# A change to a kernel

A Trainium2 kernel in Tile. Each change is traced through the code before it is run; then its result is given, and at the end why.

## The inputs

From the reference program:

~~~python
D_MODEL = 1024
BATCH = 1
SEQ = 512
DEPTH = 1
D_RNN = D_MODEL
RNN_BLOCKS = 8
RNN_BLOCK_W = D_RNN // RNN_BLOCKS
CONV_RNN = 4
RG_LRU_C = 8.0
DIFF_HEADS = 4
DIFF_HEAD_DIM = 64
DIFF_QK = DIFF_HEADS * 2 * DIFF_HEAD_DIM
DIFF_WIDTH = DIFF_HEADS * 2 * DIFF_HEAD_DIM
FOX_HEADS = 8
FOX_HEAD_DIM = 64
FOX_WIDTH = FOX_HEADS * FOX_HEAD_DIM
N_BUCKETS = 32
MAX_EXACT = N_BUCKETS // 2
MAX_DISTANCE = 128
Q_BLOCK = 128
D_FF = ((8 * D_MODEL // 3 + 127) // 128) * 128
CONV_FFN = 3
N_BRANCH = 3
EPS = 1e-6
IN_WIDTHS = (D_RNN, D_RNN, DIFF_QK, DIFF_QK, DIFF_WIDTH, FOX_WIDTH, FOX_WIDTH, FOX_WIDTH, FOX_HEADS, N_BRANCH * D_MODEL)
N_IN = int(sum(IN_WIDTHS))
IN_SPLITS = tuple(int(v) for v in np.cumsum(IN_WIDTHS)[:-1])
kernel_name = "hybrid_rglru_diffattn_fox_gated_trunk"
~~~

The reference program's inputs, by name, type and shape:

~~~text
x: float32 [1, 512, 1024]
norm1_g: float32 [1, 1024]
w_in: float32 [1, 1024, 8200]
rnn_conv_w: float32 [1, 4, 1024]
rnn_conv_b: float32 [1, 1024]
rg_w_r: float32 [1, 8, 128, 128]
rg_b_r: float32 [1, 1024]
rg_w_i: float32 [1, 8, 128, 128]
rg_b_i: float32 [1, 1024]
rg_a: float32 [1, 1024]
diff_lq1: float32 [1, 64]
diff_lk1: float32 [1, 64]
diff_lq2: float32 [1, 64]
diff_lk2: float32 [1, 64]
diff_subln_g: float32 [1, 128]
rel_bias: float32 [32, 4]
fox_b_f: float32 [1, 8]
gate_b: float32 [1, 3, 1024]
w_br_rnn: float32 [1, 1024, 1024]
w_br_diff: float32 [1, 512, 1024]
w_br_fox: float32 [1, 512, 1024]
w_out: float32 [1, 1024, 1024]
norm2_g: float32 [1, 1024]
ffn_up: float32 [1, 1024, 5632]
ffn_conv_w: float32 [1, 3, 5632]
ffn_conv_b: float32 [1, 5632]
ffn_down: float32 [1, 2816, 1024]
final_g: float32 [1024]
~~~

## The kernel

This version passes the check below. Parts that the changes do not touch are left out, as marked.

~~~python
from contextlib import ExitStack
import numpy as np
import concourse.bass as bass
import concourse.tile as tile
from concourse import bacc, mybir
from concourse.bass_utils import run_bass_kernel_spmd
from concourse.masks import make_identity
F32 = mybir.dt.float32
F32R = mybir.dt.float32r
AF = mybir.ActivationFunctionType
ALU = mybir.AluOpType
ADD, SUB, MUL, MAX = ALU.add, ALU.subtract, ALU.mult, ALU.max
S = 512
D = 1024
KD = D // 128
NT = S // 128
DFF = 2816
# ... lines 18 to 23 stand in the diff
COLS = [("g1", 8), ("cw", 32), ("cb", 8), ("br", 8), ("bi", 8), ("ra", 8), ("gb", 24),
        ("g2", 8), ("fw", 132), ("fb", 44), ("sg", 1)]
COFF = {}
_o = 0
for _n, _w in COLS:
    COFF[_n] = _o
    _o += _w
NCOL = _o
ROFF = {"fbf": 0, "lam": 8}
NROW = 264
T_XR, T_GR, T_DQ, T_DK, T_FQ, T_FK, T_GT = 0, 8, 16, 20, 24, 28, 32
def build(ctx, tc, A, out):
# ... lines 36 to 49 stand in the diff
        return psa.tile([128, 512], F32, name=name, tag="at")
    def small(shape, name):
        return sm.tile(shape, F32, name=name, tag=name)
    def mm(ps, a, b, start, stop):
        PE.matmul(ps, a, b, start=start, stop=stop)
    def mm3(ps, pairs):
        n = len(pairs) * 3
        j = 0
        for (ah, al, bh, bl) in pairs:
            for (a, b) in ((al, bh), (ah, bl), (ah, bh)):
                mm(ps, a, b, j == 0, j == n - 1)
                j += 1
    def load_w(ap, n):
        raw = wpool.tile([128, 1056], F32, name="wr", tag="wr")
        hi = wpool.tile([128, 1056], F32R, name="wh", tag="wh", bufs=2)
        lo = wpool.tile([128, 1056], F32R, name="wl", tag="wl", bufs=2)
        nc.sync.dma_start(raw[:, :n], ap)
# ... lines 67 to 90 stand in the diff
        V.tensor_scalar(den, y, 2.0, None, op0=ADD)
        V.reciprocal(den, den)
        z = small(shape, name + "z")
        V.tensor_mul(z, y, den)
        z2 = small(shape, name + "q")
        V.tensor_mul(z2, z, z)
        p = small(shape, name + "p")
        V.tensor_scalar(p, z2, 2.0 / 15, 2.0 / 13, op0=MUL, op1=ADD)
        for c in (11, 9, 7, 5, 3, 1):
            V.tensor_mul(p, p, z2)
            V.tensor_scalar(p, p, 2.0 / c, None, op0=ADD)
        V.tensor_mul(dst, p, z)
    cols = const.tile([128, NCOL], F32, name="cols")
    SC.dma_start(cols, A["cols"])
    rows = const.tile([128, NROW], F32, name="rows")
    def col(n, j, w=1):
        return cols[:, COFF[n] + j:COFF[n] + j + w]
    xraw = [pg("xraw") for _ in range(KD)]
    for k in range(KD):
        nc.sync.dma_start(xraw[k], A["xT"][:, k, :])
    xh, xl = [], []
    for k in range(KD):
        h = pg("xh", F32R)
        l = pg("xl", F32R)
        SC.activation(h, xraw[k], AF.Copy, scale=col("g1", k))
        V.scalar_tensor_tensor(l, xraw[k], col("g1", k), h, op0=MUL, op1=SUB)
        xh.append(h)
        xl.append(l)
    ss1 = const.tile([128, 2, NT], F32, name="ss1")
    for t in range(NT):
        for hf in range(2):
            xt = pg("xt")
            SC.dma_start(xt, A["x"][128 * t:128 * (t + 1), 512 * hf:512 * (hf + 1)])
            SC.activation(xt, xt, AF.Square, accum_out=ss1[:, hf, t:t + 1])
    ssum = small([128, NT], "ssum")
    V.tensor_add(ssum, ss1[:, 0, :], ss1[:, 1, :])
    rs1c = rsqrt_col(ssum, NT, "rs1", 1.0 / D)
    rs1 = const.tile([128, NT], F32, name="rs1")
    V.tensor_copy(rs1, rs1c)
    ident = const.tile([128, 128], F32, name="ident")
    make_identity(nc, ident)
# ... lines 132 to 135 left out
    mask = const.tile([128, 128], F32, name="mask")
    SC.dma_start(mask, A["mask"])
    flip = const.tile([128, 128], F32, name="flip")
    SC.dma_start(flip, A["flip"])
    SC.dma_start(rows, A["rows"].partition_broadcast(128))
# ... lines 141 to 145 left out
    V.tensor_copy(rsx.rearrange("p (t c) -> p t c", t=NT), rs1.unsqueeze(2).broadcast_to([128, NT, 128]))
    rsb = const.tile([128, 512], F32, name="rsb")
    psr = abank("psr")
    for t in range(NT):
        PE.transpose(psr[:, 128 * t:128 * (t + 1)], rsx[:, 128 * t:128 * (t + 1)], ident)
    SC.copy(rsb, psr)
    bps = abank("bps")
    PE.matmul(bps[0:4, :], relb, oh, start=True, stop=True)
# ... lines 154 to 156 left out
    V.memset(bneg, NEG)
    bdr = dram.tile([4, 640], F32, name="bdr")
    SC.dma_start(bdr[:, 0:512], bsb)
    SC.dma_start(bdr[:, 512:640], bneg)
    slabs = []
    dvh = [None] * NT
    dvl = [None] * NT
    fv = [[None, None] for _ in range(NT)]
    flog = const.tile([128, NT, 8], F32, name="flog")
    def vchunk(ap, ntile, kper, n, evac):
        pst = [bank("psv") for _ in range(NT)]
        for w in range(ntile):
            hi, lo = load_w(ap[w], kper * n)
            for kk in range(kper):
                k = w * kper + kk
                wh = hi[:, kk * n:(kk + 1) * n]
                wl = lo[:, kk * n:(kk + 1) * n]
                for t in range(NT):
                    ts_ = slice(128 * t, 128 * (t + 1))
                    for j, (a, b) in enumerate(((xl[k], wh), (xh[k], wl), (xh[k], wh))):
# ... lines 177 to 182 stand in the diff
        SC.activation(h, ps, AF.Copy, scale=rs1[:, t:t + 1])
        V.scalar_tensor_tensor(l, ps, rs1[:, t:t + 1], h, op0=MUL, op1=SUB)
        dvh[t], dvl[t] = h, l
    def ev_fv(g):
        def ev(t, ps):
            p = pg("fv", F32R)
            pv = p.rearrange("p (u x d) -> p u x d", u=2, x=4)
            src = ps[:, 0:256].rearrange("p (u x d) -> p u x d", u=2, x=2)
            for x in range(2):
                h = pv[:, :, 3 * x, :]
                l = pv[:, :, 1 + x, :]
                SC.activation(h, src[:, :, x, :], AF.Copy, scale=rs1[:, t:t + 1])
                V.scalar_tensor_tensor(l, src[:, :, x, :], rs1[:, t:t + 1], h, op0=MUL, op1=SUB)
            fv[t][g] = p
            if g == 1:
                V.scalar_tensor_tensor(flog[:, t, :], ps[:, 256:264], rs1[:, t:t + 1],
# ... lines 199 to 206 stand in the diff
        hk = pg("hk")
        SC.dma_start(hk, bass.AP(base.tensor, base.offset, [[1, 128], [1, 512]]))
        pb = abank("psj")
        PE.matmul(pb, flip, hk, start=True, stop=True)
        SC.copy(tl, pb)
        slabs.append(tl)
    lamw = rows[:, ROFF["lam"]:ROFF["lam"] + 256].rearrange("p (a b) -> p a b", a=4)
    lamp = pg("lamp")[:, 0:128].rearrange("p (a b) -> p a b", a=2)
    V.tensor_mul(lamp, lamw[:, 0::2, :], lamw[:, 1::2, :])
    lams = small([128, 2], "lams")
    V.tensor_reduce(lams, lamp, axis=mybir.AxisListType.X, op=ADD)
    lame = small([128, 2], "lame")
    SC.activation(lame, lams, AF.Exp)
# ... lines 220 to 246 stand in the diff
    rex = small([128, 8], "rex")
    SC.activation(rex, rab, AF.Exp, scale=-1.0)
    sp = const.tile([128, 8], F32, name="sp")
    log1p_exp_neg(sp, rex, [128, 8], "ra")
    rmx = small([128, 8], "rmx")
    V.tensor_scalar(rmx, ra, -1.0, 0.0, op0=MUL, op1=MAX)
    V.tensor_add(sp, sp, rmx)
    sp4 = const.tile([128, 8], F32, name="sp4")
    nsp4 = const.tile([128, 8], F32, name="nsp4")
    V.tensor_scalar(sp4, sp, 4.0, None, op0=MUL)
    V.tensor_scalar(nsp4, sp, -4.0, None, op0=MUL)
    hb = const.tile([128, 40], F32, name="hb")
    V.tensor_scalar(hb[:, 0:16], cols[:, COFF["br"]:COFF["br"] + 16], 0.5, None, op0=MUL)
    V.tensor_scalar(hb[:, 16:40], col("gb", 0, 24), 0.5, None, op0=MUL)
    sg8 = const.tile([128, 1], F32, name="sg8")
# ... lines 262 to 267 stand in the diff
        mm3(ps, [(hi[:, 128 * k:128 * (k + 1)], lo[:, 128 * k:128 * (k + 1)], xh[k], xl[k]) for k in range(KD)])
        return ps
# ... lines 270 to 299 stand in the diff
        qk[key, "k"] = (kd, kl)
    def scores(key, m, i):
        qs = qk[key, "q"]
        kd, kl = qk[key, "k"]
        n = 128 * (i + 1)
        a = slice(64 * m, 64 * (m + 1))
        ps = abank("pss")
        mm(ps[:, :n], qs[m][a, 128 * i:n], kl[a, :n], True, False)
        mm(ps[:, :n], qs[m][:, 128 * i:n], kd[m][:, :n], False, True)
        return ps
    def transposed(ws, j):
# ... lines 311 to 318 stand in the diff
    def diff_head(h, res):
        ws = []
        for i in range(NT):
            n = 128 * (i + 1)
            p = []
            nm = small([128, 2], "nm")
            mx = small([128, 2], "mx")
# ... lines 326 to 332 stand in the diff
            V.tensor_scalar(nm, mx, -1.0, None, op0=MUL)
            for m in range(2):
                SC.activation(p[m][:, :n], p[m][:, :n], AF.Exp, bias=nm[:, m:m + 1], accum_out=sm_[:, m:m + 1])
            rc = small([128, 2], "rc")
            V.reciprocal(rc, sm_)
            V.tensor_mul(rc[:, 1:2], rc[:, 1:2], nlam)
            V.tensor_scalar(p[0][:, :n], p[0][:, :n], rc[:, 0:1], None, op0=MUL)
# ... lines 340 to 345 stand in the diff
            yield
        po = abank("pso")
        hs = slice(128 * h, 128 * (h + 1))
        for j in range(NT):
            wh, wl = wt[j]
# ... lines 351 to 369 stand in the diff
        V.tensor_mul(v, v, y)
        V.tensor_scalar(v, v, -0.5, 1.5, op0=MUL, op1=ADD)
        V.tensor_mul(v, v, y)
# ... lines 373 to 428 stand in the diff
    def rnn_x(c):
        rgw = pg("rgw")[:, 0:256]
        nc.sync.dma_start(rgw, A["rg_t"][c])
        rh = pg("rgh", F32R)[:, 0:256]
        rl = pg("rgl", F32R)[:, 0:256]
        SC.copy(rh, rgw)
        G.tensor_sub(rl, rgw, rh)
        psx = proj(T_XR + c, "psx")
        xs = pg("xs")
        V.tensor_mul(xs, psx, rsb)
        xc = pg("xc")
        SC.activation(xc, xs, AF.Identity, scale=col("cw", 3 * 8 + c), bias=col("cb", c))
        for j in (2, 1, 0):
            s = 3 - j
            V.scalar_tensor_tensor(xc[:, s:], xs[:, :512 - s], col("cw", j * 8 + c), xc[:, s:], op0=MUL, op1=ADD)
        ch = pg("ch", F32R)
        cl = pg("cl", F32R)
        SC.copy(ch, xc)
        G.tensor_sub(cl, xc, ch)
        st[c] = [rh, rl, xc, ch, cl]
    def rnn_g(c):
        psg = proj(T_GR + c, "psg")
        gr = pg("gr")
        V.tensor_mul(gr, psg, rsb)
        q = pg("gq")
        SC.activation(q, gr, AF.Square)
        V.tensor_scalar(q, q, GELU_A, 1.0, op0=MUL, op1=ADD)
        G.tensor_mul(q, q, gr)
        SC.activation(q, q, AF.Tanh, scale=GELU_C)
        V.scalar_tensor_tensor(gr, q, 1.0, gr, op0=ADD, op1=MUL)
        rh, rl, xc, ch, cl = st[c]
        pr = abank("psg1")
        mm3(pr, [(rh[:, 0:128], rl[:, 0:128], ch, cl)])
        pi = abank("psg2")
        mm3(pi, [(rh[:, 128:256], rl[:, 128:256], ch, cl)])
        t = pg("tr")
        SC.activation(t, pr, AF.Tanh, scale=0.5, bias=hb[:, c:c + 1])
        ti = pg("ti")
        SC.activation(ti, pi, AF.Tanh, scale=0.5, bias=hb[:, 8 + c:9 + c])
        a = pg("a")
        SC.activation(a, t, AF.Exp, scale=nsp4[:, c:c + 1], bias=nsp4[:, c:c + 1])
        SC.activation(t, t, AF.Tanh, scale=sp4[:, c:c + 1], bias=sp4[:, c:c + 1])
        a2 = pg("a2")
        SC.activation(a2, a, AF.Square)
        V.scalar_tensor_tensor(a2, a2, 1.0, t, op0=ADD, op1=MUL)
        V.scalar_tensor_tensor(xc, ti, 1.0, xc, op0=ADD, op1=MUL)
        st[c] = (a, a2, xc, gr)
    def rnn_end(cs):
        for c in cs:
            a, a2, xc, gr = st[c]
            SC.activation(a2, a2, AF.Sqrt, scale=0.25)
        for c in cs:
            a, a2, xc, gr = st[c]
            G.tensor_mul(xc, xc, a2)
            hh = pg("hh")
            V.tensor_tensor_scan(hh, a, xc, 0.0, op0=MUL, op1=ADD)
            V.scalar_tensor_tensor(gr, gr, 0.5, hh, op0=MUL, op1=MUL)
            h = pg("yrh", F32R)
            l = pg("yrl", F32R)
            SC.copy(h, gr)
            G.tensor_sub(l, gr, h)
            yr[c] = (h, l)
    yd, yf = [], []
    macc = [None] * KD
    gz = {}
    brw = {}
    def gate(b, c):
        ps = proj(T_GT + 8 * b + c, "psgt")
        z = pg("z")
        V.tensor_mul(z, ps, rsb)
        SC.activation(z, z, AF.Tanh, scale=0.5, bias=hb[:, 16 + 8 * b + c:17 + 8 * b + c])
        gz[b, c] = z
    def prod(b, c):
        if b == 0:
            bh, bl = load_w(A["br_r"][c], 1024)
            ys, n = yr, 8
        else:
            bh, bl = load_w(A["br_d" if b == 1 else "br_f"][c], 512)
            ys, n = (yd, 4) if b == 1 else (yf, 4)
        ps = bank("psbr")
        mm3(ps, [(bh[:, 128 * k:128 * (k + 1)], bl[:, 128 * k:128 * (k + 1)], ys[k][0], ys[k][1])
                 for k in range(n)])
        z = gz[b, c]
        V.scalar_tensor_tensor(z, z, 1.0, ps, op0=ADD, op1=MUL)
        if macc[c] is None:
            macc[c] = z
        else:
            G.tensor_add(z, z, macc[c])
            macc[c] = z
    ms = []
    def merge(c):
        h = pg("mh", F32R)
        l = pg("ml", F32R)
# ... lines 522 to 574 stand in the diff
    for k in range(KD):
        raw = wpool.tile([128, 1056], F32, name="wr", tag="wr")
        nc.sync.dma_start(raw[:, :1024], A["w_out"][128 * k:128 * (k + 1), :])
        hl = []
        for hf in range(2):
            h = pg("woh", F32R)
            l = pg("wol", F32R)
            SC.copy(h, raw[:, 512 * hf:512 * (hf + 1)])
            V.tensor_sub(l, raw[:, 512 * hf:512 * (hf + 1)], h)
            hl.append((h, l))
        wo.append(hl)
    x1 = []
    h2h = [pg("h2h", F32R) for _ in range(KD)]
    h2l = [pg("h2l", F32R) for _ in range(KD)]
    for t in range(NT):
        ts_ = slice(128 * t, 128 * (t + 1))
        ss = small([128, 2], "ss2")
        xs = []
        for hf in range(2):
            ps = bank("pswo")
            mm3(ps, [(ms[k][0][:, ts_], ms[k][1][:, ts_], wo[k][hf][0], wo[k][hf][1]) for k in range(KD)])
            x1t = pg("x1")
            nc.sync.dma_start(x1t, A["x"][ts_, 512 * hf:512 * (hf + 1)])
            V.tensor_add(x1t, ps, x1t)
            xs.append(x1t)
            sqj = pg("sqj")
            SC.activation(sqj, x1t, AF.Square, accum_out=ss[:, hf:hf + 1])
        x1.append(xs)
        s1 = small([128, 1], "ss2s")
        V.tensor_add(s1, ss[:, 0:1], ss[:, 1:2])
        rs2 = rsqrt_col(s1, 1, "rs2", 1.0 / D)
        for hf in range(2):
            hx = pg("hx")
            V.tensor_scalar(hx, xs[hf], rs2, None, op0=MUL)
            pt = abank("psh")
            for kk in range(4):
                PE.transpose(pt[:, 128 * kk:128 * (kk + 1)], hx[:, 128 * kk:128 * (kk + 1)], ident)
            for kk in range(4):
                k = 4 * hf + kk
                src = pt[:, 128 * kk:128 * (kk + 1)]
                SC.activation(h2h[k][:, ts_], src, AF.Copy, scale=col("g2", k))
                V.scalar_tensor_tensor(h2l[k][:, ts_], src, col("g2", k), h2h[k][:, ts_], op0=MUL, op1=SUB)
# ... lines 617 to 620 left out
    def up(idx, name, w, b):
        hi, lo = load_w(A["up_t"][idx], 1024)
        ps = bank(name)
        mm3(ps, [(hi[:, 128 * k:128 * (k + 1)], lo[:, 128 * k:128 * (k + 1)], h2h[k], h2l[k]) for k in range(KD)])
        u = pg("u" + name)
        SC.activation(u, ps, AF.Identity, scale=w[2], bias=b)
        for j in (1, 0):
            s = 2 - j
            V.scalar_tensor_tensor(u[:, s:], ps[:, :512 - s], w[j], u[:, s:], op0=MUL, op1=ADD)
        return u
    acts = []
    for c in range(NF):
        ug = up(c, "psug", [col("fw", 44 * j + c) for j in range(3)], col("fb", c))
        uv = up(NF + c, "psuv", [fwh[:, 22 * j + c:22 * j + c + 1] for j in range(3)], fwh[:, 66 + c:67 + c])
        q = pg("gq")
        SC.activation(q, ug, AF.Square)
        V.tensor_scalar(q, q, GELU_A, 1.0, op0=MUL, op1=ADD)
        V.tensor_mul(q, q, ug)
        SC.activation(q, q, AF.Tanh, scale=GELU_C)
        V.scalar_tensor_tensor(ug, q, 1.0, ug, op0=ADD, op1=MUL)
        V.tensor_mul(ug, ug, uv)
        acts.append(split(ug, "act"))
    ss3 = const.tile([128, NT, 2], F32, name="ss3")
    NP = NF // 2
    NLAST = 3
    for hf in range(2):
        pst = [bank("psd") for _ in range(NT)]
        wd = []
        for p in range(NP):
            wd.append(None)
        held = []
        def dmm(t, k, hi, lo):
            kk = k % 2
            ts_ = slice(128 * t, 128 * (t + 1))
            wh = hi[:, 512 * kk:512 * (kk + 1)]
            wl = lo[:, 512 * kk:512 * (kk + 1)]
            ah, al = acts[k]
            for j, (a, b) in enumerate(((al, wh), (ah, wl), (ah, wh))):
                mm(pst[t], a[:, ts_], b, k == 0 and j == 0, k == NF - 1 and j == 2)
        for p in range(NP):
            hi, lo = load_w(A["dn_t"][hf, p], 1024)
            if p < NP - NLAST:
                for kk in range(2):
                    for t in range(NT):
                        dmm(t, 2 * p + kk, hi, lo)
            else:
                held.append((p, hi, lo))
        for t in range(NT):
            for p, hi, lo in held:
                for kk in range(2):
                    dmm(t, 2 * p + kk, hi, lo)
# ... lines 672 to 674 left out
            SC.activation(sqj, xx, AF.Square, accum_out=ss3[:, t, hf:hf + 1])
    fgp = []
    for hf in range(2):
        fg = pg("fg")
        nc.sync.dma_start(fg, A["final_g"][512 * hf:512 * (hf + 1)].partition_broadcast(128))
        fgp.append(fg)
    for t in range(NT):
        s1 = small([128, 1], "ss3s")
# ... lines 683 to 687 left out
def _bucket():
    n = np.arange(512)
    nf = np.maximum(n, 1).astype(np.float32)
    large = 16 + (np.log(nf / np.float32(16)) / np.float32(np.log(8.0)) * np.float32(16)).astype(np.int32)
    return np.where(n < 16, n, np.minimum(large, 31))
def _tiles(w, kper=8, n=128):
    k, m = w.shape
    a = w.reshape(k // (128 * kper), kper, 128, m // n, n)
    return np.ascontiguousarray(a.transpose(0, 3, 2, 1, 4)).reshape(-1, 128, kper * n)
def layout(i):
    f = {k: np.asarray(v) for k, v in i.items()}
    x = f["x"][0]
    w = f["w_in"][0]
    o = np.cumsum([0, 1024, 1024, 512, 512, 512, 512, 512, 512, 8, 3072])
    part = [w[:, o[j]:o[j + 1]] for j in range(10)]
    cat = np.concatenate
    A = {}
    A["x"] = np.ascontiguousarray(x)
    A["xT"] = np.ascontiguousarray(x.T.reshape(8, 128, 512).transpose(1, 0, 2))
    A["w_t"] = _tiles(cat([part[0], part[1], part[2], part[3], part[5], part[6], part[9]], axis=1))
    A["wv_d"] = _tiles(part[4], 2, 512)
    A["wv_f0"] = _tiles(part[7][:, :256], 4, 256)
    A["wv_f1"] = _tiles(cat([part[7][:, 256:], part[8]], axis=1), 4, 264)
    A["br_r"] = _tiles(f["w_br_rnn"][0])
    A["br_d"] = _tiles(f["w_br_diff"][0], 4)
    A["br_f"] = _tiles(f["w_br_fox"][0], 4)
    A["w_out"] = np.ascontiguousarray(f["w_out"][0])
    A["up_t"] = _tiles(f["ffn_up"][0])
    d = f["ffn_down"][0].reshape(NF // 2, 2, 128, 2, 512).transpose(3, 0, 2, 1, 4)
    A["dn_t"] = np.ascontiguousarray(d).reshape(2, NF // 2, 128, 1024)
    A["rg_t"] = np.ascontiguousarray(cat([f["rg_w_r"][0], f["rg_w_i"][0]], axis=2))
    def c(v):
        return v.reshape(-1, 128).T
    A["cols"] = np.ascontiguousarray(cat([
        c(f["norm1_g"][0]), c(f["rnn_conv_w"][0]), c(f["rnn_conv_b"][0]), c(f["rg_b_r"][0]), c(f["rg_b_i"][0]),
        c(f["rg_a"][0]), c(f["gate_b"][0]), c(f["norm2_g"][0]), c(f["ffn_conv_w"][0]), c(f["ffn_conv_b"][0]),
        c(f["diff_subln_g"][0])], axis=1))
    A["final_g"] = np.ascontiguousarray(f["final_g"])
    A["rows"] = cat([f["fox_b_f"][0], f["diff_lq1"][0], f["diff_lk1"][0], f["diff_lq2"][0],
                     f["diff_lk2"][0]])
    A["rel_bias"] = np.ascontiguousarray(f["rel_bias"])
    A["onehot"] = (np.arange(32)[:, None] == _bucket()[::-1][None, :]).astype(np.float32)
    p = np.arange(128)
    A["mask"] = np.where(p[None, :] <= p[:, None], 0.0, NEG).astype(np.float32)
    A["flip"] = (p[None, :] == 127 - p[:, None]).astype(np.float32)
    return A
def kernel(**inputs):
    arrays = layout(inputs)
    nc = bacc.Bacc("TRN2", target_bir_lowering=False, num_devices=1)
    aps = {n: nc.dram_tensor(n + "_in", a.shape, mybir.dt.from_np(a.dtype), kind="ExternalInput").ap()
           for n, a in arrays.items()}
    out = nc.dram_tensor("y_out", (S, D), F32, kind="ExternalOutput").ap()
    with tile.TileContext(nc) as tc, ExitStack() as ctx:
        build(ctx, tc, aps, out)
    r = run_bass_kernel_spmd(nc, [{n + "_in": a for n, a in arrays.items()}], core_ids=[0])
    return r.results[0]["y_out"].reshape(1, S, D)
~~~

## The check

Each version is built for the chip and then run in the instruction-level simulator with its race detector on. The run must end, and the outputs must be finite and agree with the reference within bounds. A version can fail by a data race, a semaphore race, a deadlock, NaN or inf, wrong values, a read of memory that it has not written, or a refusal by the build. The simulator fills memory that was never written with NaN and refuses most reads of bytes that still belong to an earlier tile. Tile gives a tile its slot at its first write; tiles of one tag take their slots in the order in which the code first writes them, while other ready work may be reordered; a deadlock over slots is found when the kernel is built.

## Change 1, to the kernel above

~~~diff
--- before.py
+++ after.py
@@ -18,6 +18,8 @@
 NF = DFF // 128
 EPS = 1e-6
 NEG = -1.0e30
+NPG = 54
+NAT = 26
 LAM_INIT = 0.2
 GELU_C = 0.7978845608028654
 GELU_A = 0.044715
@@ -36,14 +38,18 @@
     nc = tc.nc
     PE, V, SC, G = nc.tensor, nc.vector, nc.scalar, nc.gpsimd
     const = ctx.enter_context(tc.tile_pool(name="const", bufs=1))
-    page = ctx.enter_context(tc.tile_pool(name="page", bufs=80))
+    page = ctx.enter_context(tc.tile_pool(name="page", bufs=NPG))
     wpool = ctx.enter_context(tc.tile_pool(name="wpool", bufs=3))
     sm = ctx.enter_context(tc.tile_pool(name="sm", bufs=4))
     psm = ctx.enter_context(tc.tile_pool(name="psm", bufs=4, space=bass.MemoryType.PSUM))
     psa = ctx.enter_context(tc.tile_pool(name="psa", bufs=4, space=bass.MemoryType.PSUM))
+    att_ctx = ExitStack()
+    apool = [att_ctx.enter_context(tc.tile_pool(name="apool", bufs=NAT))]
     dram = ctx.enter_context(tc.tile_pool(name="dram", bufs=1, space=bass.MemoryType.DRAM))
     def pg(name, dt=F32):
         return page.tile([128, 512], dt, name=name, tag="pg")
+    def ag(name, dt=F32):
+        return apool[0].tile([128, 512], dt, name=name, tag="at")
     def bank(name):
         return psm.tile([128, 512], F32, name=name, tag="mm")
     def abank(name):
@@ -67,24 +73,29 @@
         SC.copy(hi[:, :n], raw[:, :n])
         V.tensor_sub(lo[:, :n], raw[:, :n], hi[:, :n])
         return hi, lo
-    def split(src, name):
-        h = pg(name + "h", F32R)
-        l = pg(name + "l", F32R)
+    def split(src, name, al=None):
+        al = al or pg
+        h = al(name + "h", F32R)
+        l = al(name + "l", F32R)
         SC.copy(h, src)
         V.tensor_sub(l, src, h)
         return h, l
+    I32 = mybir.dt.int32
     def rsqrt_col(ss, n, out_name, scale):
         v = small([128, n], out_name + "v")
         V.tensor_scalar(v, ss, scale, EPS, op0=MUL, op1=ADD)
-        s = small([128, n], out_name + "s")
-        SC.activation(s, v, AF.Sqrt)
         y = small([128, n], out_name + "y")
-        V.reciprocal(y, s)
         t = small([128, n], out_name + "t")
-        V.tensor_mul(t, v, y)
-        V.tensor_mul(t, t, y)
-        V.tensor_scalar(t, t, -0.5, 1.5, op0=MUL, op1=ADD)
-        V.tensor_mul(y, y, t)
+        V.tensor_scalar(t.bitcast(I32), v.bitcast(I32), 1, None, op0=ALU.logical_shift_right)
+        V.tensor_scalar(y.bitcast(I32), t.bitcast(I32), -1, 0x5F3759DF, op0=MUL, op1=ADD)
+        for _ in range(3):
+            if n == 1:
+                V.scalar_tensor_tensor(t, y, v, y, op0=MUL, op1=MUL)
+            else:
+                V.tensor_mul(t, y, y)
+                V.tensor_mul(t, t, v)
+            V.tensor_scalar(t, t, -0.5, 1.5, op0=MUL, op1=ADD)
+            V.tensor_mul(y, y, t)
         return y
     def log1p_exp_neg(dst, y, shape, name):
         den = small(shape, name + "d")
@@ -177,6 +188,19 @@
                         mm(pst[t][:, :n], a[:, ts_], b, k == 0 and j == 0, k == KD - 1 and j == 2)
         for t in range(NT):
             evac(t, pst[t])
+    def vchunk_t(ap, kper, n, evac):
+        w = [load_w(ap[0], kper * n), load_w(ap[1], kper * n)]
+        for t in range(NT):
+            ts_ = slice(128 * t, 128 * (t + 1))
+            ps = bank("psv")
+            for k in range(KD):
+                hi, lo = w[k // kper]
+                kk = k % kper
+                wh = hi[:, kk * n:(kk + 1) * n]
+                wl = lo[:, kk * n:(kk + 1) * n]
+                for j, (a, b) in enumerate(((xl[k], wh), (xh[k], wl), (xh[k], wh))):
+                    mm(ps[:, :n], a[:, ts_], b, k == 0 and j == 0, k == KD - 1 and j == 2)
+            evac(t, ps)
     def ev_dv(t, ps):
         h = pg("dvh", F32R)
         l = pg("dvl", F32R)
@@ -199,8 +223,6 @@
                                        rows[:, ROFF["fbf"]:ROFF["fbf"] + 8], op0=MUL, op1=ADD)
         return ev
     vchunk(A["wv_d"], 4, 2, 512, ev_dv)
-    vchunk(A["wv_f1"], 2, 4, 264, ev_fv(1))
-    vchunk(A["wv_f0"], 2, 4, 256, ev_fv(0))
     for h in range(4):
         tl = pg("slab")
         base = bdr[h:h + 1, 0:1]
@@ -220,27 +242,6 @@
     nlam = const.tile([128, 1], F32, name="nlam")
     V.tensor_sub(nlam, lame[:, 1:2], lame[:, 0:1])
     V.tensor_scalar(nlam, nlam, -LAM_INIT, None, op0=ADD)
-    fl = flog.rearrange("p t h -> p (t h)")
-    fab = small([128, 32], "fab")
-    SC.activation(fab, fl, AF.Abs)
-    fex = small([128, 32], "fex")
-    SC.activation(fex, fab, AF.Exp, scale=-1.0)
-    fsp = small([128, 32], "fsp")
-    log1p_exp_neg(fsp, fex, [128, 32], "fl")
-    fmx = small([128, 32], "fmx")
-    V.tensor_scalar(fmx, fl, -1.0, 0.0, op0=MUL, op1=MAX)
-    V.tensor_add(fsp, fsp, fmx)
-    psf = abank("psf")
-    for t in range(NT):
-        PE.transpose(psf[0:8, 128 * t:128 * (t + 1)], fsp[:, 8 * t:8 * (t + 1)], ident)
-    nls = pg("nls")[0:8, :]
-    V.tensor_copy(nls, psf[0:8, :])
-    nck = pg("nck")[0:8, :]
-    one8 = pg("one8")[0:8, :]
-    V.memset(one8, 1.0)
-    V.tensor_tensor_scan(nck, one8, nls, 0.0, op0=MUL, op1=ADD)
-    cdr = dram.tile([8, 512], F32, name="cdr")
-    SC.dma_start(cdr, nck)
     ra = col("ra", 0, 8)
     rab = small([128, 8], "rab")
     SC.activation(rab, ra, AF.Abs)
@@ -262,6 +263,28 @@
     V.tensor_scalar(sg8, col("sg", 0), 1.0 - LAM_INIT, None, op0=MUL)
     epsc = const.tile([128, 1], F32, name="epsc")
     V.memset(epsc, EPS)
+    cdr = dram.tile([8, 512], F32, name="cdr")
+    def fox_prep():
+        fl = flog.rearrange("p t h -> p (t h)")
+        fab = small([128, 32], "fab")
+        SC.activation(fab, fl, AF.Abs)
+        fex = small([128, 32], "fex")
+        SC.activation(fex, fab, AF.Exp, scale=-1.0)
+        fsp = small([128, 32], "fsp")
+        log1p_exp_neg(fsp, fex, [128, 32], "fl")
+        fmx = small([128, 32], "fmx")
+        V.tensor_scalar(fmx, fl, -1.0, 0.0, op0=MUL, op1=MAX)
+        V.tensor_add(fsp, fsp, fmx)
+        psf = abank("psf")
+        for t in range(NT):
+            PE.transpose(psf[0:8, 128 * t:128 * (t + 1)], fsp[:, 8 * t:8 * (t + 1)], ident)
+        nls = pg("nls")[0:8, :]
+        V.tensor_copy(nls, psf[0:8, :])
+        nck = pg("nck")[0:8, :]
+        one8 = pg("one8")[0:8, :]
+        V.memset(one8, 1.0)
+        V.tensor_tensor_scan(nck, one8, nls, 0.0, op0=MUL, op1=ADD)
+        nc.sync.dma_start(cdr, nck)
     def proj(idx, name):
         hi, lo = load_w(A["w_t"][idx], 1024)
         ps = bank(name)
@@ -270,30 +293,30 @@
     qk = {}
     def q_tile(key, tq):
         psq = proj(tq, "psq")
-        qf = pg("qf")
+        qf = ag("qf")
         V.scalar_tensor_tensor(qf, psq, 0.125, rsb, op0=MUL, op1=MUL)
         qs = []
         for m in range(2):
             a = slice(64 * m, 64 * (m + 1))
             b = slice(64 * (1 - m), 64 * (2 - m))
-            q = pg("qs", F32R)
+            q = ag("qs", F32R)
             SC.copy(q[a], qf[a])
             V.tensor_sub(q[b], qf[a], q[a])
             qs.append(q)
         qk[key, "q"] = qs
     def k_tile(key, tk):
         psk = proj(tk, "psk")
-        kf = pg("kf")
+        kf = ag("kf")
         V.tensor_mul(kf, psk, rsb)
         kd = []
         for m in range(2):
             a = slice(64 * m, 64 * (m + 1))
             b = slice(64 * (1 - m), 64 * (2 - m))
-            k = pg("kd", F32R)
+            k = ag("kd", F32R)
             SC.copy(k[a], kf[a])
             SC.copy(k[b], kf[a])
             kd.append(k)
-        kl = pg("kl", F32R)
+        kl = ag("kl", F32R)
         for m in range(2):
             a = slice(64 * m, 64 * (m + 1))
             V.tensor_sub(kl[a], kf[a], kd[m][a])
@@ -311,8 +334,8 @@
         ps = abank("pst")
         for i in range(j, NT):
             PE.transpose(ps[:, 128 * i:128 * (i + 1)], ws[i][:, 128 * j:128 * (j + 1)], ident)
-        h = pg("wth", F32R)
-        l = pg("wtl", F32R)
+        h = ag("wth", F32R)
+        l = ag("wtl", F32R)
         SC.copy(h[:, 128 * j:], ps[:, 128 * j:])
         V.tensor_sub(l[:, 128 * j:], ps[:, 128 * j:], h[:, 128 * j:])
         return h, l
@@ -326,7 +349,7 @@
             sm_ = small([128, 2], "sum")
             for m in range(2):
                 ps = scores(("d", h), m, i)
-                sc = pg("sc")
+                sc = ag("sc")
                 V.tensor_tensor_reduce(sc[:, :n], ps[:, :n], slabs[h][:, 512 - n:], 1.0, NEG, ADD, MAX,
                                        mx[:, m:m + 1])
                 p.append(sc)
@@ -340,6 +363,7 @@
             V.scalar_tensor_tensor(p[0][:, :n], p[1][:, :n], rc[:, 1:2], p[0][:, :n], op0=MUL, op1=ADD)
             ws.append(p[0])
             yield
+        yield "B"
         wt = []
         for j in range(NT):
             wt.append(transposed(ws, j))
@@ -351,19 +375,19 @@
             c = slice(128 * j, 512)
             for x, (a, b) in enumerate(((dvl[j][:, hs], wh), (dvh[j][:, hs], wl), (dvh[j][:, hs], wh))):
                 mm(po[:, c], a, b[:, c], j == 0 and x == 0, j == NT - 1 and x == 2)
-        o = pg("o")
+        o = ag("o")
         SC.copy(o, po)
-        sq = pg("sq")
+        sq = ag("sq")
         SC.activation(sq, po, AF.Square)
         yield
-        sh, sl = split(sq, "sq")
+        sh, sl = split(sq, "sq", ag)
         yield
         pn = abank("psn")
         mm(pn, ones_r, sl, True, False)
         mm(pn, ones_r, sh, False, True)
-        v = pg("v")
+        v = ag("v")
         V.tensor_scalar(v, pn, 1.0 / 128, EPS, op0=MUL, op1=ADD)
-        y = pg("y")
+        y = ag("y")
         SC.activation(y, v, AF.Sqrt)
         V.reciprocal(y, y)
         V.tensor_mul(v, v, y)
@@ -373,56 +397,59 @@
         V.scalar_tensor_tensor(o, o, sg8, v, op0=MUL, op1=MUL)
         res.append(split(o, "yd"))
         yield
-    def fox_pair(u, res):
-        o = pg("o")
-        tmp = pg("otmp")
-        for m in range(2):
-            hd = 2 * u + m
-            ckb = pg("ckb")
-            nc.sync.dma_start(ckb, cdr[hd, :].partition_broadcast(128))
-            ckm = pg("ckm")
-            G.tensor_tensor(ckm.rearrange("p (t c) -> p t c", t=NT), ckb.rearrange("p (t c) -> p t c", t=NT),
-                            mask.unsqueeze(1).broadcast_to([128, NT, 128]), op=ADD)
-            ws = []
-            for i in range(NT):
-                n = 128 * (i + 1)
-                ps = scores(("f", u), m, i)
-                sc = pg("sc")
-                mx = small([128, 2], "mx")
-                nm = small([128, 1], "nm1")
-                dg = slice(128 * i, n)
-                if i:
-                    V.tensor_tensor_reduce(sc[:, :128 * i], ps[:, :128 * i], ckb[:, :128 * i], 1.0, NEG, ADD, MAX,
-                                           mx[:, 0:1])
-                V.tensor_tensor_reduce(sc[:, dg], ps[:, dg], ckm[:, dg], 1.0, mx[:, 0:1] if i else NEG, ADD, MAX,
-                                       mx[:, 1:2])
-                V.tensor_scalar(nm, mx[:, 1:2], -1.0, None, op0=MUL)
-                sm_ = small([128, 1], "sum1")
-                SC.activation(sc[:, :n], sc[:, :n], AF.Exp, bias=nm, accum_out=sm_)
-                rc = small([128, 1], "rc1")
-                V.reciprocal(rc, sm_)
-                V.tensor_scalar(sc[:, :n], sc[:, :n], rc, None, op0=MUL)
-                ws.append(sc)
-                if i % 2:
-                    yield
-            wt = []
-            for j in range(NT):
-                wt.append(transposed(ws, j))
-                if j % 2:
-                    yield
-            po = abank("pso")
-            g, uu = u // 2, u % 2
-            vs = slice(256 * uu + 128 * m, 256 * uu + 128 * (m + 1))
-            for j in range(NT):
-                wh, wl = wt[j]
-                c = slice(128 * j, 512)
-                mm(po[:, c], fv[j][g][:, vs], wl[:, c], j == 0, False)
-                mm(po[:, c], fv[j][g][:, vs], wh[:, c], False, j == NT - 1)
-            a = slice(64 * m, 64 * (m + 1))
-            b = slice(64 * (1 - m), 64 * (2 - m))
-            SC.copy(tmp[a], po[b])
-            V.tensor_add(o[a], po[a], tmp[a])
-        res.append(split(o, "yf"))
+    fo = {}
+    def fox_head(hd, res):
+        u, m = hd // 2, hd % 2
+        ckb = ag("ckb")
+        nc.sync.dma_start(ckb, cdr[hd, :].partition_broadcast(128))
+        ckm = ag("ckm")
+        G.tensor_tensor(ckm.rearrange("p (t c) -> p t c", t=NT), ckb.rearrange("p (t c) -> p t c", t=NT),
+                        mask.unsqueeze(1).broadcast_to([128, NT, 128]), op=ADD)
+        ws = []
+        for i in range(NT):
+            n = 128 * (i + 1)
+            ps = scores(("f", u), m, i)
+            sc = ag("sc")
+            mx = small([128, 2], "mx")
+            nm = small([128, 1], "nm1")
+            dg = slice(128 * i, n)
+            if i:
+                V.tensor_tensor_reduce(sc[:, :128 * i], ps[:, :128 * i], ckb[:, :128 * i], 1.0, NEG, ADD, MAX,
+                                       mx[:, 0:1])
+            V.tensor_tensor_reduce(sc[:, dg], ps[:, dg], ckm[:, dg], 1.0, mx[:, 0:1] if i else NEG, ADD, MAX,
+                                   mx[:, 1:2])
+            V.tensor_scalar(nm, mx[:, 1:2], -1.0, None, op0=MUL)
+            sm_ = small([128, 1], "sum1")
+            SC.activation(sc[:, :n], sc[:, :n], AF.Exp, bias=nm, accum_out=sm_)
+            rc = small([128, 1], "rc1")
+            V.reciprocal(rc, sm_)
+            V.tensor_scalar(sc[:, :n], sc[:, :n], rc, None, op0=MUL)
+            ws.append(sc)
+            if i % 2:
+                yield
+        yield "B"
+        wt = []
+        for j in range(NT):
+            wt.append(transposed(ws, j))
+            if j % 2:
+                yield
+        po = abank("pso")
+        g, uu = u // 2, u % 2
+        vs = slice(256 * uu + 128 * m, 256 * uu + 128 * (m + 1))
+        for j in range(NT):
+            wh, wl = wt[j]
+            c = slice(128 * j, 512)
+            mm(po[:, c], fv[j][g][:, vs], wl[:, c], j == 0, False)
+            mm(po[:, c], fv[j][g][:, vs], wh[:, c], False, j == NT - 1)
+        if m == 0:
+            fo[u] = (ag("o"), ag("otmp"))
+        o, tmp = fo[u]
+        a = slice(64 * m, 64 * (m + 1))
+        b = slice(64 * (1 - m), 64 * (2 - m))
+        SC.copy(tmp[a], po[b])
+        V.tensor_add(o[a], po[a], tmp[a])
+        if m == 1:
+            res.append(split(o, "yf"))
         yield
     yr = [None] * KD
     st = {}
@@ -522,53 +549,76 @@
         SC.activation(h, macc[c], AF.Copy, scale=0.5)
         V.scalar_tensor_tensor(l, macc[c], 0.5, h, op0=MUL, op1=SUB)
         ms.append((h, l))
-    def interleave(gens, items):
+    P, PG, PB = 5.2, 6.5, 2.6
+    def qi(kind, h):
+        tq, tk = (T_DQ, T_DK) if kind == "d" else (T_FQ, T_FK)
+        return [(P, lambda: q_tile((kind, h), tq + h)), (P, lambda: k_tile((kind, h), tk + h))]
+    def ri(c):
+        return [(P, lambda: rnn_x(c)), (PG, lambda: rnn_g(c))]
+    def re(cs):
+        return [(0.1, lambda: rnn_end(cs))]
+    def gi(b, c):
+        return [(P, lambda: gate(b, c))]
+    def pi_(b, c):
+        return [(P if b == 0 else PB, lambda: prod(b, c))]
+    def emit(gens, items):
         items = list(items)
-        stages = []
-        for g, n in gens:
-            stages.append((g, n))
-        total = sum(n for _, n in stages)
-        done, used = 0, 0
-        for g, n in stages:
-            for _ in g:
+        live = []
+        pend = list(gens)
+        nst = sum(n for _, n in pend)
+        total = sum(w for w, _ in items)
+        done = used = 0.0
+        live = [g for g, _ in pend]
+        while live:
+            for g in list(live):
+                try:
+                    r = next(g)
+                except StopIteration:
+                    live.remove(g)
+                    continue
+                if r == "B":
+                    live.remove(g)
+                    tails.append(g)
+                    continue
                 done += 1
-                want = min(len(items), (len(items) * done + total - 1) // total)
-                while used < want:
-                    items[used]()
-                    used += 1
-        while used < len(items):
-            items[used]()
-            used += 1
-    def qi(h, tq, key):
-        return [lambda: q_tile((key, h), T_DQ + h if key == "d" else T_FQ + h),
-                lambda: k_tile((key, h), T_DK + h if key == "d" else T_FK + h)]
-    def ri(c):
-        return [lambda: rnn_x(c), lambda: rnn_g(c)]
-    def re(cs):
-        return [lambda: rnn_end(cs)]
-    def gi(b, c):
-        return [lambda: gate(b, c)]
-    def pi_(b, c):
-        return [lambda: prod(b, c)]
-    ND, NX = 11, 9
-    for f in qi(0, 0, "d") + ri(0):
+                while items and used < total * done / nst:
+                    w, f = items.pop(0)
+                    f()
+                    used += w
+        for w, f in items:
+            f()
+    tails = []
+    def unit(gens, items):
+        t = [(g, 6) for g in tails]
+        tails.clear()
+        emit(t + [(g, 4) for g in gens], items)
+    for w, f in qi("d", 0) + ri(0):
         f()
-    plan = [
-        (("d", 0), qi(1, 0, "d") + ri(1) + re((0, 1)) + ri(2)),
-        (("d", 1), qi(2, 0, "d") + ri(3) + re((2, 3)) + ri(4)),
-        (("d", 2), qi(3, 0, "d") + ri(5) + re((4, 5)) + ri(6)),
-        (("d", 3), qi(0, 0, "f") + ri(7) + re((6, 7)) + gi(1, 0) + gi(1, 1) + gi(1, 2)),
-        (("f", 0), qi(1, 0, "f") + pi_(1, 0) + pi_(1, 1) + pi_(1, 2) + [f for c in range(3, 8) for f in gi(1, c) + pi_(1, c)]),
-        (("f", 1), qi(2, 0, "f") + [f for c in range(0, 4) for f in gi(0, c) + pi_(0, c)]),
-        (("f", 2), qi(3, 0, "f") + [f for c in range(4, 8) for f in gi(0, c) + pi_(0, c)]),
-        (("f", 3), [f for c in range(0, 8) for f in gi(2, c)]),
-    ]
-    for (kind, u), items in plan:
-        if kind == "d":
-            interleave([(diff_head(u, yd), ND)], items)
-        else:
-            interleave([(fox_pair(u, yf), NX)], items)
+    g1 = [f for c in range(8) for f in gi(1, c)]
+    p1 = [f for c in range(8) for f in pi_(1, c)]
+    vf = [(10, lambda: vchunk_t(A["wv_f1"], 4, 264, ev_fv(1))), (10, lambda: vchunk_t(A["wv_f0"], 4, 256, ev_fv(0))),
+          (1, fox_prep)]
+    DH, F = diff_head, fox_head
+    unit([DH(0, yd)], qi("d", 1) + ri(1) + re((0, 1)) + ri(2))
+    unit([DH(1, yd)], qi("d", 2) + ri(3) + re((2, 3)) + g1[:2])
+    unit([DH(2, yd)], qi("d", 3) + g1[2:6] + vf[:1])
+    unit([DH(3, yd)], qi("f", 0) + vf[1:] + g1[6:] + ri(4))
+    unit([F(0, yf)], qi("f", 1)[:1] + ri(5))
+    unit([F(1, yf)], qi("f", 1)[1:] + re((4, 5)) + p1[:4])
+    unit([F(2, yf)], qi("f", 2)[:1] + p1[4:] + ri(6)[:1])
+    unit([F(3, yf)], qi("f", 2)[1:] + ri(6)[1:] + ri(7)[:1])
+    unit([F(4, yf)], qi("f", 3)[:1] + ri(7)[1:] + re((6, 7)) + gi(0, 0))
+    unit([F(5, yf)], qi("f", 3)[1:] + [f for c in range(0, 1) for f in pi_(0, c)] + gi(0, 1) + pi_(0, 1))
+    unit([F(6, yf)], [f for c in range(2, 4) for f in gi(0, c) + pi_(0, c)])
+    unit([F(7, yf)], [f for c in range(4, 6) for f in gi(0, c) + pi_(0, c)])
+    unit([], [f for c in range(6, 8) for f in gi(0, c) + pi_(0, c)])
+    att_ctx.close()
+    apool[0] = ctx.enter_context(tc.tile_pool(name="fpool", bufs=NAT))
+    for w, f in gi(2, 0) + gi(2, 1):
+        f()
     for c in range(KD):
+        if c + 2 < KD:
+            gate(2, c + 2)
         prod(2, c)
         merge(c)
     wo = []
~~~

### Trace

1. Hunks in order.
 - Constants: NPG = 54, NAT = 26.
 - Pools: `page` goes from 80 bufs to NPG; a new `apool` (tag "at", NAT slots, `att_ctx`) serves a new `ag`.
 - `split` takes `al`, defaulting to `pg`. `rsqrt_col` becomes an integer seed plus three Newton rounds.
 - `vchunk_t` is new: one "mm" bank per t, two weight tiles held. The two fox `vchunk` calls go.
 - The fox decay code moves into `fox_prep`; `cdr` is written from the sync queue.
 - `q_tile`, `k_tile`, `transposed`, and the tiles of `diff_head` move to `ag`; a `yield "B"` is added.
 - `fox_pair` becomes `fox_head` per head, with `fo[u]` carrying o and tmp.
 - The interleaver becomes `emit`/`unit` with `tails`; the plan is rewritten. `att_ctx.close()` and a `fpool` come before the last gates and merges.

2. Space. Old pages: 80 x 2048 = 163840 bytes per partition. New: 54 x 2048 = 110592, plus 26 x 2048 = 53248, again 163840. `wpool` is unchanged, and the small tags `rs1s` and `rs2s` disappear. `apool` is the last SBUF pool opened, so closing it before opening `fpool` leaves the sum no larger. SBUF did not grow.

3. `rsqrt_col`. Is the seed sound? The shift writes t as int32, then `-1` and `0x5F3759DF` go through fp32 arithmetic, which the Trainium skill's VectorE page says is exact only below 2^24. Values near 2^29 to 2^30 lose about six low bits, a relative error near 1e-5 in a seed already off by a few percent. Three rounds of `y*(1.5-0.5*v*y*y)` bring that to fp32 level. For n = 1, `scalar_tensor_tensor(t, y, v, y)` gives (y*v)*y with v as a [128,1] scalar; for n = 4 two multiplies do it. The values hold.

4. `vchunk_t`. wv_f1 is cut with kper 4, so two tiles of 4 k each cover KD = 8; "wh" and "wl" have bufs=2, so both can be held. Width 4*264 = 1056 fits the raw tile. First matmul k=0, j=0 starts, k=7, j=2 stops; each t has its own bank. `ev_fv(1)` still writes `flog[:, t, :]` for every t.

5. Names and order in the plan. Is anything read in Python before it exists?
 - `fox_prep` runs in unit DH(3), after both fox value chunks; F(0) reads `cdr` afterwards, and Tile tracks that tile across queues.
 - ("f",0) is made with DH(3), ("f",1) by the end of F(1), ("f",2) by F(3), ("f",3) by F(5); each is ahead of its heads at F(2), F(4), F(6).
 - p1 starts in the F(1) unit; DH(3)'s tail finished in the F(0) unit, so `yd` has four entries.
 - re((6,7)) falls in F(4), and prod(0,0) in F(5), so `yr` is full.
 - F(7)'s tail runs in `unit([], ...)`, before prod(2,·).
 - `fo[u]` is set by the m = 0 tail, one unit before the m = 1 tail. 
 All names have writers.

6. `apool` on first trips: q_tile takes 3 and k_tile 4; a diff head holds 8 score pages, falling to 4 as p[1] dies, and its tail adds 8 transposed pages. Whether 26 always suffices is close and is left aside, because the page pool must be counted first.

7. Page pool after the merges. Who still allocates from `pg`? `merge` uses `pg("mh")`, `pg("ml")`: 8 x 2 = 16 pages. The w_out loop is unchanged: `h = pg("woh", F32R)`, `l = pg("wol", F32R)` for 8 k and 2 hf, 32 pages. `h2h` and `h2l` are 16 pages by `pg`. Nothing printed sends these to `fpool`; `ag` is not called in that part, so its 26 slots serve no printed tile.

8. Lifetimes there. `mm3(ps, [(ms[k][0][:, ts_], ... wo[k][hf][0], wo[k][hf][1]) for k in range(KD)])` reads all 16 ms and all 32 wo pages on every t, the last at t = 3. So 48 pages are held until t = 3's matmuls. Six slots of 54 are left. 

9. Trip t = 0: x1t hf 0 takes one, sqj one (soon free), x1t hf 1 one, sqj again. The two x1 pages are kept in `x1`. Then hx, transposes, and first writes `h2h[k][:, ts_]`, `h2l[k][:, ts_]` for k = 0..3: 8 pages. 48 + 2 + 8 = 58 > 54 before hf 0 ends. The h2 pages are still read later by `up`, so none frees.

10. Could t = 3 matmuls run ahead and free wo? pswo tiles use tag "mm" with 4 banks: t = 0 and t = 1 fill them. t = 0's banks are evacuated, so t = 2's matmuls may go too; then t = 1's banks need `V.tensor_add(x1t, ps, x1t)`, and t = 1's x1t is first written, in tag order, after the h2 pages of t = 0. Those wait for a slot. t = 3's banks therefore never come free, wo and ms are never released, and h2 never gets a slot: a cycle. The old 80 slots held 48 + 16 + 8 = 72 plus transients, which explains why the earlier code closed.

11. A second place of the same kind: `acts.append(split(ug, "act"))` keeps the default `pg`, 22 x 2 = 44 pages, with 16 h2 pages live until the last `up`: 42 + 16 = 58 > 54 before c = 21. The psd banks come after all psug/psuv in tag order, and acts are read again at hf = 1, so no act frees early.

12. Weighing. Arithmetic, names, banks and total bytes hold. The two slot shortages do not depend on schedule, since first writes of tag "pg" keep code order. The w_out stage meets it first, and a slot cycle is found when the kernel is built, before any value or race could show. The forecast is a deadlock over "pg" slots.

Verdict before the run: it deadlocks (chance of passing: 3 in 100).

### Result

The version deadlocked.

~~~text
DeadlockException: Deadlock detected!
Tile rgl_2380 (needed by I-2382, InstTensorTensor from kernel.py::462) is waiting for a slot of tag 'pg' of pool 'page' (bufs=54); all of that tag's slots are held by dvh_337, dvh_341, dvh_345, dvh_349, dvl_338, dvl_342, dvl_346, dvl_350, fv_1803, fv_1834, fv_1865, fv_1896, fv_2096, fv_2126, fv_2156, fv_2186, rgh_2379, rgw_2377, xh_101, xh_105, xh_109, xh_113, xh_117, xh_121, xh_125, xh_97, xl_102, xl_106, xl_110, xl_114, xl_118, xl_122, xl_126, xl_98, ydh_1431, ydh_1936, ydl_1432, ydl_1937, yrh_1296, yrh_1304, yrh_871, yrh_879, yrl_1297, yrl_1305, yrl_872, yrl_880, z_1339, z_1411, z_1585, z_1 [cut]
Tile psg_2720 (needed by I-2721, InstMatmult from kernel.py::60) is waiting for a slot of tag 'mm' of pool 'psm' (bufs=4); all of that tag's slots are held by psg_2448, psq_2536, psx_2389, psx_2648.
Tile wh_2943 (needed by I-2946, InstTensorCopy from kernel.py::73) is waiting for a slot of tag 'wh' (without tag= or offset=, a tile's tag is its name) of pool 'wpool' (bufs=2); all of that tag's slots are held by wh_2715, wh_2811.
Tile wr_3015 (needed by I-3018, InstDMACopy from kernel.py::72) is waiting for a slot of tag 'wr' (without tag= or offset=, a tile's tag is its name) of pool 'wpool' (bufs=3); all of that tag's slots are held by wr_2942, wr_2975, wr_2995.
If the tiles on a line above must be live at the same time, raise bufs= for their tag or give some of them another tag.
  line 790, in kernel: with tile.TileContext(nc) as tc, ExitStack() as ctx:
~~~

## Trying a fix

`rgl` at `rnn_x(4)`, in unit `DH(3)`, finds 54 pages held: 16 xh/xl, 8 dvh/dvl, 8 fv, 8 yrh/yrl, 4 ydh/ydl, rgh and rgw. The cut list must end in the 8 z of `g1`, making 54. The z wait for `p1`, which needs four `yd`; the last comes from `DH(3)`'s tail, after `rgl` in tag order. The rewritten plan, with `NPG = 54`, sets this off; even without c4, `ri(5)` in `F(0)` would have to wait until `dv` ends. A repair must run recurrences before `fv` fills and gates after `dv` ends. Attention itself peaks at 22 of 26. The unused `fpool` must also take h2 and x1, since ms plus wo hold 48 and acts later 44.

~~~diff
--- before.py
+++ after.py
@@ -601,15 +601,15 @@
     DH, F = diff_head, fox_head
     unit([DH(0, yd)], qi("d", 1) + ri(1) + re((0, 1)) + ri(2))
-    unit([DH(1, yd)], qi("d", 2) + ri(3) + re((2, 3)) + g1[:2])
-    unit([DH(2, yd)], qi("d", 3) + g1[2:6] + vf[:1])
-    unit([DH(3, yd)], qi("f", 0) + vf[1:] + g1[6:] + ri(4))
-    unit([F(0, yf)], qi("f", 1)[:1] + ri(5))
-    unit([F(1, yf)], qi("f", 1)[1:] + re((4, 5)) + p1[:4])
-    unit([F(2, yf)], qi("f", 2)[:1] + p1[4:] + ri(6)[:1])
-    unit([F(3, yf)], qi("f", 2)[1:] + ri(6)[1:] + ri(7)[:1])
-    unit([F(4, yf)], qi("f", 3)[:1] + ri(7)[1:] + re((6, 7)) + gi(0, 0))
-    unit([F(5, yf)], qi("f", 3)[1:] + [f for c in range(0, 1) for f in pi_(0, c)] + gi(0, 1) + pi_(0, 1))
-    unit([F(6, yf)], [f for c in range(2, 4) for f in gi(0, c) + pi_(0, c)])
-    unit([F(7, yf)], [f for c in range(4, 6) for f in gi(0, c) + pi_(0, c)])
+    unit([DH(1, yd)], qi("d", 2) + ri(3) + re((2, 3)) + ri(4))
+    unit([DH(2, yd)], qi("d", 3) + ri(5) + re((4, 5)) + vf[:1])
+    unit([DH(3, yd)], qi("f", 0) + vf[1:])
+    unit([F(0, yf)], qi("f", 1)[:1] + g1[:3])
+    unit([F(1, yf)], qi("f", 1)[1:] + g1[3:] + p1)
+    unit([F(2, yf)], qi("f", 2)[:1] + ri(6))
+    unit([F(3, yf)], qi("f", 2)[1:] + re((6,)))
+    unit([F(4, yf)], qi("f", 3)[:1])
+    unit([F(5, yf)], qi("f", 3)[1:] + ri(7) + re((7,)))
+    unit([F(6, yf)], [f for c in range(0, 3) for f in gi(0, c) + pi_(0, c)])
+    unit([F(7, yf)], [f for c in range(3, 6) for f in gi(0, c) + pi_(0, c)])
     unit([], [f for c in range(6, 8) for f in gi(0, c) + pi_(0, c)])
     att_ctx.close()
@@ -635,6 +635,6 @@
         wo.append(hl)
     x1 = []
-    h2h = [pg("h2h", F32R) for _ in range(KD)]
-    h2l = [pg("h2l", F32R) for _ in range(KD)]
+    h2h = [ag("h2h", F32R) for _ in range(KD)]
+    h2l = [ag("h2l", F32R) for _ in range(KD)]
     for t in range(NT):
         ts_ = slice(128 * t, 128 * (t + 1))
@@ -644,5 +644,5 @@
             ps = bank("pswo")
             mm3(ps, [(ms[k][0][:, ts_], ms[k][1][:, ts_], wo[k][hf][0], wo[k][hf][1]) for k in range(KD)])
-            x1t = pg("x1")
+            x1t = ag("x1")
             nc.sync.dma_start(x1t, A["x"][ts_, 512 * hf:512 * (hf + 1)])
             V.tensor_add(x1t, ps, x1t)
~~~

In code order page demand now stays within 54: 51 in `DH(3)`, 52 with two z in `F(0)`, 52 at `p1`, 53 at `rnn_g(6)` and `rnn_g(7)`, 51 in `F(6)`. Attention peaks at 22 of 26. Later `fpool` holds 16 h2 plus 8 x1, while pages hold 48 plus transients, then 44 acts plus a few. Bytes are unchanged. Risks are the thin margins, left-out lines that may allocate pages, and the integer seed in `rsqrt_col`, whose values no run has yet shown. Chance of passing: 77 in 100.

The patched version passed the check.

The run confirms that the new plan and the moved h2 and x1 pages fit together; no run tested either alone, and none was on a chip. It cures the fault, giving up overlap: `F(4)` carries one item. "must run recurrences before `fv` fills and gates after `dv` ends" is false: `ri(6)` and `ri(7)` follow, and `g1[:3]` starts in `F(0)`. "must also take h2 and x1" is too strong: wo pages could move.

## Why change 1 failed

A slot of a tag is given at first write in code order, as the check states, so the pages live at that point in code order must fit while nothing held can end without a later page. Before the change one pool of 80 slots served every page, each attention stage ended before the next began, and only three branch gates were issued ahead of the fox stages.

On a chip. The build stops while the instructions are being ordered, so no program exists and nothing reaches a chip.

The trace in hindsight. The outcome was right by a wrong place: the trace found a "pg" slot cycle after the merges, while the build stopped earlier, in `rnn_x(4)`. Step 7 decided it by turning to the merges before the attention units were counted for "pg".

Step 12, "The w_out stage meets it first", is false: the DH(3) unit does. Step 1, which moves "the tiles of `diff_head`" to `ag`, is too wide: `res.append(split(o, "yd"))` still takes its two pages from `pg`, and the message lists four of them. Step 6, "holds 8 score pages", is false: p[1] dies in each row, so three kept plus two is 5. Step 11's "42 + 16 = 58" omits the 8 x1 pages; 66 is right, and its conclusion stands.

The later shortages of steps 9 to 11 follow from the printed code, but no run showed them alone. The patched version removes both by taking h2 and x1 from `ag`. Its pass also shows that 26 slots suffice for attention under its plan, which step 6 left aside.

To carry over. When a change shrinks a Tile pool and reorders the work that uses it, count the live pages of the tag at each step of the new plan in code order, starting with the first, and add the pages that one instruction needs together.
